# A change to a kernel

A Trainium2 kernel in Tile. Each change is traced through the code before it is run; then its result is given, and at the end why.

## The inputs

From the reference program:

~~~python
D_MODEL = 1024
BATCH = 1
SEQ = 512
DEPTH = 2
MEM_LEN = 256
MAX_POS_OFFSET = 4096
DN_HEADS = 4
DN_HEAD_DIM = 128
DN_KEY_DIM = DN_HEADS * DN_HEAD_DIM
DN_QKV_DIM = 3 * DN_KEY_DIM
DN_CONV = 4
DN_CHUNK = 64
SW_HEADS = 8
SW_HEAD_DIM = 64
SW_DIM = SW_HEADS * SW_HEAD_DIM
SW_BRANCHES = ((128, 1), (512, 4), (2048, 16))
SW_BLOCK = 128
ROPE_THETA = 10000.0
IN_SPLITS = (DN_QKV_DIM, DN_KEY_DIM, DN_HEADS, DN_HEADS, SW_DIM, SW_DIM, SW_DIM)
HYB_IN = sum(IN_SPLITS)
HYB_MIX = DN_KEY_DIM + SW_DIM
S5_GROUP = 16
S5_GROUPS = D_MODEL // S5_GROUP
S5_STATE = 64
X_HEADS = 4
X_HEAD_DIM = D_MODEL // X_HEADS
FFN_HIDDEN = -(-8 * D_MODEL // (3 * 256)) * 256
N_EVEN = (DEPTH + 1) // 2
N_ODD = DEPTH // 2
DEEPNORM_ALPHA = (2 * DEPTH) ** 0.25
DEEPNORM_BETA = (8 * DEPTH) ** -0.25
LN_EPS = 1e-5
RMS_EPS = 1e-6
kernel_name = 'hybrid_deltanet_dilated_s5_block'
~~~

The reference program's inputs, by name, type and shape:

~~~text
x: float32 [1, 512, 1024]
mem: float32 [1, 256, 1024]
positions: int32 [1, 512]
hyb_w_in: float32 [1, 1024, 3592]
dn_conv_w: float32 [1, 4, 1536]
dn_a_log: float32 [1, 4]
dn_dt_bias: float32 [1, 4]
dn_norm_g: float32 [1, 128]
hyb_w_out: float32 [1, 1024, 1024]
s5_a_re: float32 [1, 64, 64]
s5_a_im: float32 [1, 64, 64]
s5_log_dt: float32 [1, 64]
s5_b_re: float32 [1, 64, 64, 16]
s5_b_im: float32 [1, 64, 64, 16]
s5_c_re: float32 [1, 64, 16, 64]
s5_c_im: float32 [1, 64, 16, 64]
s5_d: float32 [1, 1024]
s5_glu_wo: float32 [1, 1024, 1024]
s5_glu_wg: float32 [1, 1024, 1024]
ln_mix_g: float32 [2, 1024]
ln_mix_b: float32 [2, 1024]
xq_w: float32 [2, 1024, 1024]
xk_w: float32 [2, 1024, 1024]
xv_w: float32 [2, 1024, 1024]
xo_w: float32 [2, 1024, 1024]
ln_x_g: float32 [2, 1024]
ln_x_b: float32 [2, 1024]
ffn_wg: float32 [2, 1024, 2816]
ffn_wu: float32 [2, 1024, 2816]
ffn_wd: float32 [2, 2816, 1024]
ln_ffn_g: float32 [2, 1024]
ln_ffn_b: float32 [2, 1024]
~~~

## The kernel

This version passes the check below. Parts that the changes do not touch are left out, as marked.

~~~python
import heapq
import math
from contextlib import ExitStack
from itertools import chain
import numpy as np
from concourse import bass, mybir
F32 = mybir.dt.float32
F32R = mybir.dt.float32r
I32 = mybir.dt.int32
AF = mybir.ActivationFunctionType
OP = mybir.AluOpType
AX = mybir.AxisListType
P = 128
D = 1024
S = 512
KT = D // P
NT = S // P
MEM = 256
FFN = 2816
ALPHA = float(np.float32(4 ** 0.25))
NEG = -1.0e30
TWO_PI = 2.0 * math.pi
MAGIC = 12582912.0
AHEAD = 200
KEEP = {"ps": (1, 14), "t2": (6, 10), "tiny": (3, 8)}
T2 = 13
GELU_C = math.sqrt(2.0 / math.pi)
LN_EPS = 1e-5
TAIL = 8
TRIES = 40
FILL = 1
PRE = 1
GATE = 5
STEPS = (4, 2)
LATER = 100
FFN_PARTS = ((0, 6), (6, 11))
def _cody_waite():
    parts, rest = [], TWO_PI
    for bits in (8, 10, 10):
        e = math.floor(math.log2(rest)) + 1
        q = 2.0 ** (e - bits)
        c = math.floor(rest / q) * q
        parts.append(c)
        rest -= c
    parts.append(float(np.float32(rest)))
    return parts
CW = _cody_waite()
# ... lines 48 to 62 left out
    off = 0
# ... lines 64 to 79 left out
    def __init__(self, order, name):
        self._order, self._name = order, name
    def __getattr__(self, fn):
        def call(*args, **kw):
            self._order.add([(self._name, fn, args, kw)])
        return call
class Order:
    LAT = 0.2
    LATS = {("act", "act"): 0.02, ("act", "dve"): 0.145, ("act", "pe"): 0.28, ("dve", "dve"): 0.127, ("dve", "act"): 0.2,
            ("dve", "pe"): 0.23, ("pe", "pe"): 0.0, ("pool", "dve"): 0.07, ("pool", "pool"): 0.1}
    def __init__(self, tc):
        self.tc, nc = tc, tc.nc
        self.eng = {"pe": nc.tensor, "act": nc.scalar, "dve": nc.vector, "pool": nc.gpsimd, "sp": nc.sync}
        self.ops, self.hist, self.tags, self.masks = [], {}, {}, {}
        self.bias = 0
        self.T, self.A, self.V, self.G, self.SP = (Engine(self, n) for n in ("pe", "act", "dve", "pool", "sp"))
    def either(self, *calls):
        self.add(list(calls))
    def tile(self, pool, shape, dt, name, tag, bufs):
        t = pool.tile(shape, dt, name=name, tag=tag, bufs=bufs)
        ap = t[:]
        self.tags[ap.tensor.name] = (tag, bufs)
        return t
# ... lines 103 to 134 left out
    def hit(a, b):
        return (a[0] < b[1] and b[0] < a[1]) if isinstance(a, tuple) else bool(a & b)
    @staticmethod
    def covers(a, b):
        return (a[0] <= b[0] and b[1] <= a[1]) if isinstance(a, tuple) else not (b & ~a)
# ... lines 140 to 157 left out
        for _, c in list(o.ap)[1:]:
# ... lines 159 to 169 left out
            ptr = sum(1 for k in ("bias", "scale") if hasattr(kw.get(k), "tensor")) + ("accum_out" in kw)
# ... lines 171 to 230 left out
    def scratch(self, ap):
        self.hist.setdefault(ap.tensor.name, ([], []))
# ... lines 233 to 256 left out
        free = {tag: [0.0] * b for tag, b in bufs.items()}
# ... lines 258 to 264 left out
        live, end = set(), {}
# ... lines 266 to 378 left out
    def issue(self):
        seq, prio = self.ops, [op.prio for op in self.ops]
        self.issued = self.order(seq, prio)
        with self.tc.manual_schedule():
            for op, (e, fn, args, kw, _) in self.issued:
                op.inst = getattr(self.eng[e], fn)(*args, **kw)
def _size(ap):
    n = 1
    for _, c in list(ap.ap)[1:]:
        n *= c
    return n
def _bytes(ap):
    n = 1
    for _, c in ap.ap:
        n *= c
    return n * 4
def run(steps):
    for _ in steps:
        pass
class Trunk:
    def __init__(self, tc, a, stack, dbg=None):
        self.tc, self.nc, self.a, self.dbg = tc, tc.nc, a, dbg or {}
        self.o = Order(tc)
        self.n = 0
        self.stack = stack
        pool = lambda name, bufs, **k: stack.enter_context(tc.tile_pool(name=name, bufs=bufs, **k))
        self.cp = pool("const", 1)
        self.bigp = pool("big", 16)
        self.wp = pool("w", 2)
        self.tp = pool("t", 2)
        self.ps = pool("ps", 8, space=bass.MemoryType.PSUM)
        self.dram = pool("dram", 1, space=bass.MemoryType.DRAM)
    def nm(self, s):
        self.n += 1
        return f"{s}_{self.n}"
    def big(self, dt=F32R):
        return self.o.tile(self.bigp, [P, 2048], dt, self.nm("big"), "big", 16)
    def bank(self):
        return self.o.tile(self.ps, [P, 512], F32, self.nm("ps"), "ps", 8)
    def t2(self, dt=F32):
        return self.o.tile(self.tp, [P, 512], dt, self.nm("t2"), "t2", T2)
    def tiny(self, w):
        return self.o.tile(self.tp, [P, 64], F32, self.nm("tiny"), "tiny", 8)[:, :w]
    def const(self, shape, dt=F32, name="c"):
        return self.cp.tile(shape, dt, name=self.nm(name))
    def weights(self, w, k0, n, c0, width):
        key = (w.tensor.name, k0, c0)
        if key in self.early:
            return self.early.pop(key)
        bias, self.o.bias = self.o.bias, self.o.bias - AHEAD
        res = self._load(w[k0 * P:(k0 + n) * P, c0:c0 + width].rearrange("(k p) c -> p k c", p=P), n, width)
        self.o.bias = bias
        return res
    def _load(self, view, n, w, steps=1, between=None):
        raw = self.o.tile(self.wp, [P, 1024], F32, self.nm("raw"), "raw", 2)
        hi = self.o.tile(self.wp, [P, 1024], F32R, self.nm("hi"), "hi", 4)
        lo = self.o.tile(self.wp, [P, 1024], F32R, self.nm("lo"), "lo", 4)
# ... lines 436 to 444 left out
    def mm3(self, out, l, r, first, last):
        mm = self.o.T.matmul
        mm(out, l[0], r[0], start=first, stop=False)
        mm(out, l[0], r[1], start=False, stop=False)
        mm(out, l[1], r[0], start=False, stop=last)
# ... lines 450 to 485 left out
    def gemm_tok(self, *args, **kw):
        run(self.gemm_tok_steps(*args, **kw))
# ... lines 488 to 502 left out
    def _tok_mms(self, held, tts, pss, act, nk):
        for kt, hi, lo in held:
            for tt in tts:
                self.mm3(pss[tt], act(kt, tt), (hi, lo), kt == 0, kt == nk - 1)
    def transposes(self, src, n, width=P):
        ps = self.bank()
        for k in range(n):
            self.o.T.transpose(ps[:width, k * P:(k + 1) * P], src(k), self.ident)
        return ps
    def split(self, hi, lo, src):
        self.o.A.activation(hi, src, AF.Copy)
        self.o.V.tensor_tensor(lo, src, hi.bitcast(F32), op=OP.subtract)
    def mixer0(self, fill):
        tc, nc, a = self.tc, self.nc, self.a
        V, A, G, T = self.o.V, self.o.A, self.o.G, self.o.T
        sb = self.cp
        t2, tiny = self.t2, self.tiny
        small = lambda w, name="s", dt=F32: sb.tile([P, w], dt, name=self.nm(name), bufs=1)
        w_in = a["hyb_w_in"][0]
        xTv, _, actf, actt = self.feat_view([self.big() for _ in range(4)])
        def load_x(kt):
            xn = t2()
            self.o.SP.dma_start(xn, a["x_t"][kt * P:(kt + 1) * P])
            v = xTv[kt // 2][:, kt % 2]
            self.split(v[:, 0], v[:, 1], xn)
        self.o.bias = -1000
# ... lines 529 to 532 left out
        self.o.bias = 0
        upper = small(P, "upper")
        self.o.SP.dma_start(upper, a["upper"])
        masks = sb.tile([P, 4, P], F32, name="masks")
# ... lines 537 to 540 left out
        attm = cb[:, :1280]
# ... lines 542 to 558 left out
        cosd = sb.tile([P, 4, 2, 32], F32, name="cosd")
        sind = sb.tile([P, 4, 2, 32], F32, name="sind")
# ... lines 561 to 584 left out
        V.tensor_scalar(beta, beta, 0.5, 0.5, op0=OP.mult, op1=OP.add)
        betah = small(16, "betah")
        V.tensor_scalar(betah, beta, 0.5, None, op0=OP.mult)
# ... lines 588 to 595 left out
        V.tensor_scalar(den, e, 2.0, None, op0=OP.add)
        V.reciprocal(den, den)
        s = tiny(16)
        V.tensor_tensor(s, e, den, op=OP.mult)
        s2 = tiny(16)
        V.tensor_tensor(s2, s, s, op=OP.mult)
# ... lines 602 to 606 left out
        V.tensor_tensor(pol, pol, s2, op=OP.mult)
        V.scalar_tensor_tensor(pol, pol, 1.0, s, op0=OP.add, op1=OP.mult)
        V.tensor_scalar(xa, xa, 0.0, None, op0=OP.max)
        V.scalar_tensor_tensor(pol, pol, 2.0, xa, op0=OP.mult, op1=OP.add)
# ... lines 611 to 624 left out
        def dn_sink(m, ps):
            acc = t2()
            A.activation(acc, ps, AF.Copy, scale=convw[:, 36 + m:37 + m])
            for j in (2, 1, 0):
                sh = 3 - j
                V.scalar_tensor_tensor(acc[:, sh:], ps[:, :S - sh], convw[:, j * 12 + m:j * 12 + m + 1], acc[:, sh:],
                                       op0=OP.mult, op1=OP.add)
            th = t2()
            A.activation(th, acc, AF.Tanh, scale=0.5)
            dst = (sq, sk)[m // 4][:, m % 4] if m < 8 else t2()
            V.scalar_tensor_tensor(dst, th, 1.0, acc, op0=OP.add, op1=OP.mult)
            tp = self.transposes(lambda k: dst[:, k * P:(k + 1) * P], 4)
            tv = tp.rearrange("p (t c) -> p t c", t=4)
            h = m % 4
            hs = slice(h * P, (h + 1) * P)
            if m < 8:
                src = tv
                if m >= 4:
                    src = ktok[:, :, hs]
                    A.activation(src, tv, AF.Copy)
                junk = t2()
                for tt in range(NT):
                    o = (m // 4) * 16 + tt * 4 + h
                    A.activation(junk[:, tt * P:(tt + 1) * P], src[:, tt], AF.Square, accum_out=sums[:, o:o + 1])
                mine = lambda x: v4(x)[:, :, h]
                r, s = (rk, sums[:, 16:]) if m >= 4 else (rq, sums[:, :16])
                V.tensor_scalar(mine(r), mine(s), 4.0e-6, None, op0=OP.add)
                G.tensor_tensor(mine(r), mine(r), self.mhalf[:, :4], op=OP.pow)
            else:
                bc = v4(betah)[:, :, h:h + 1].to_broadcast([P, 4, P])
                V.tensor_tensor(vbt[:, :, hs], tv, bc, op=OP.mult)
        rq, rk = small(16, "rq"), small(16, "rk")
        def project(part):
            return self.gemm_feat(w_in, part * 512, 512, actf, S, lambda m, ps: dn_sink(part * 4 + m, ps))
        run(project(1))
        LTs, Ds = four(), four()
        hsl = lambda h: slice(h * P, (h + 1) * P)
        h4 = lambda x: x.rearrange("p (h c) -> p h c", h=4)
        bc4 = lambda m: m[:, None, :].to_broadcast([P, 4, P])
        for c in range(NT):
            gB = self.bank()
            Dc = Ds[:, c]
            for h in range(4):
                o = c * 4 + h
                T.matmul(gB[:, hsl(h)], gl[:, o:o + 1].to_broadcast([P, P]), upper, start=True, stop=True)
            for h in range(4):
                o = c * 4 + h
                V.scalar_tensor_tensor(Dc[:, hsl(h)], gB[:, hsl(h)], gc[:, o:o + 1], causal, op0=OP.subtract, op1=OP.min)
            A.activation(Dc, Dc, AF.Exp)
        rb = small(16, "rb")
        V.tensor_tensor(rb, rk, beta, op=OP.mult)
        ps = self.bank()
        T.matmul(ps[:, :16], upper[:, P - 1:P].to_broadcast([P, P]), gl, start=True, stop=True)
        egl = small(16, "egl")
        A.activation(egl, ps[:, :16], AF.Exp)
        nrbg = small(16, "nrbg")
        V.scalar_tensor_tensor(nrbg, rb, -1.0, eg, op0=OP.mult, op1=OP.mult)
        scr = self.dram.tile([4, P, 512], F32, name="scr")
        scr2 = self.dram.tile([64, 1024], F32, name="scr2")
        self.o.scratch(scr[:])
        self.o.scratch(scr2[:])
        for c in range(NT):
            ts = slice(c * P, (c + 1) * P)
            rB = self.bank()
            gr = self.bank()
            for h in range(4):
                o = c * 4 + h
                T.transpose(rB[:, hsl(h)], rb[:, o:o + 1].to_broadcast([P, P]), self.ident)
                T.matmul(gr[:, hsl(h)], sk[:, h, ts], sk[:, h, ts], start=True, stop=True)
            LT, Dc = LTs[:, c], Ds[:, c]
            for h in range(4):
                o = c * 4 + h
                V.scalar_tensor_tensor(LT[:, hsl(h)], gr[:, hsl(h)], rk[:, o:o + 1], Dc[:, hsl(h)], op0=OP.mult, op1=OP.mult)
            V.tensor_tensor(LT, LT, rB, op=OP.mult)
            self.o.SP.dma_start(scr[c], LT)
            if c < NT - 1:
                ksc = tiny(4)
                V.tensor_tensor(ksc, h4(Dc)[:, :, P - 1], rk[:, c * 4:c * 4 + 4], op=OP.mult)
                V.tensor_tensor(h4(ktok[:, c]), h4(ktok[:, c]), ksc[:, :, None].to_broadcast([P, 4, P]), op=OP.mult)
        TTs = four()
        run(project(0))
# ... lines 706 to 708 left out
        for h in range(4):
            for c in range(NT):
                blocks = bass.AP(tensor=whole.tensor, offset=whole.offset + c * P * 512 + h * P,
                                 ap=[[32 * 512 + 32, 4], [512, 32], [1, 32]])
                self.o.SP.dma_start(Lc[h * 16 + c * 4:h * 16 + c * 4 + 4], blocks)
        self.o.SP.dma_start(X, a["ident"][0:32, 0:32].partition_broadcast(64))
        tmp = t2()
        for j in range(31):
            m = 31 - j
            tv = tmp[:64, :m * (j + 1)].rearrange("p (j i) -> p j i", j=m)
            V.tensor_tensor(tv, Lc[:, j, j + 1:, None].to_broadcast([64, m, j + 1]),
                            X[:, j:j + 1, :j + 1].to_broadcast([64, m, j + 1]), op=OP.mult)
            V.tensor_tensor(X[:, j + 1:, :j + 1], X[:, j + 1:, :j + 1], tv, op=OP.subtract)
        self.o.SP.dma_start(scr2, X.rearrange("p i c -> p (i c)"))
        for c in range(NT):
            ts = slice(c * P, (c + 1) * P)
            qk = self.bank()
            for h in range(4):
                T.matmul(qk[:, hsl(h)], sk[:, h, ts], sq[:, h, ts], start=True, stop=True)
            for h in range(4):
                o = c * 4 + h
                Dh = Ds[:, c, hsl(h)]
                V.scalar_tensor_tensor(Dh, qk[:, hsl(h)], rk[:, o:o + 1], Dh, op0=OP.mult, op1=OP.mult)
        self.s5_params()
        def z_sink(tt, ps):
            th = t2()
            A.activation(th, ps, AF.Tanh, scale=0.5)
            V.scalar_tensor_tensor(th, th, 1.0, ps, op0=OP.add, op1=OP.mult)
            V.scalar_tensor_tensor(h4(zgt[:, tt]), h4(th), 0.5, bc4(normg), op0=OP.mult, op1=OP.mult)
# ... lines 738 to 741 left out
        for c in range(NT):
            self.o.SP.dma_start(Xc[:, c], s2v[c])
            Xm = t2()
            V.tensor_tensor(Xm.rearrange("p (h b i) -> p h b i", h=4, b=4), Xc[:, c, :, None, :].to_broadcast([P, 4, 4, 32]),
                            bm[:, None, :, None].to_broadcast([P, 4, 4, 32]), op=OP.mult)
            tp = self.transposes(lambda h: Xm[:, hsl(h)], 4)
            A.activation(TTs[:, c], tp, AF.Copy)
            Xms.append(Xm)
        for c in range(NT):
            XT, Xm = TTs[:, c], Xms[c]
            E = t2()
            V.tensor_tensor(h4(E), h4(LTs[:, c]), bc4(level), op=OP.mult)
            yp = self.bank()
            for h in range(4):
                T.matmul(yp[:, hsl(h)], E[:, hsl(h)], Xm[:, hsl(h)], start=True, stop=True)
            Y = t2()
            A.activation(Y, yp, AF.Copy)
            xp = self.bank()
            for h in range(4):
                T.matmul(xp[:, hsl(h)], XT[:, hsl(h)], Y[:, hsl(h)], start=True, stop=True)
            xtp = self.bank()
            for h in range(4):
                T.matmul(xtp[:, hsl(h)], Y[:, hsl(h)], XT[:, hsl(h)], start=True, stop=True)
            V.tensor_tensor(Xm, Xm, xp, op=OP.subtract)
            V.tensor_tensor(XT, XT, xtp, op=OP.subtract)
        lo_, up_ = slice(0, 64), slice(64, P)
        for c in range(NT):
            LT, XT, Xm = (h4(x) for x in (LTs[:, c], TTs[:, c], Xms[c]))
            yp = self.bank()
            for h in range(4):
                T.matmul(h4(yp)[up_, h, lo_], LT[lo_, h, up_], Xm[lo_, h, lo_], start=True, stop=True)
            Y = t2()
            A.activation(h4(Y)[up_, :, lo_], h4(yp)[up_, :, lo_], AF.Copy)
            xtp = self.bank()
            for h in range(4):
                T.matmul(h4(xtp)[lo_, h, up_], h4(Y)[up_, h, lo_], XT[up_, h, up_], start=True, stop=True)
            V.tensor_scalar(XT[lo_, :, up_], h4(xtp)[lo_, :, up_], -1.0, None, op0=OP.mult)
        mixT = [self.big() for _ in range(4)]
        mixv = [x.rearrange("p (k h q c) -> p k h c q", k=2, h=2, q=4) for x in mixT]
        self.mixT = mixT
        def to_mix(n, tt, src):
            tp = self.transposes(lambda k: src[:, k * P:(k + 1) * P], 4)
            cs = slice(tt * 32, (tt + 1) * 32)
            for u in range(2):
                v = mixv[n * 2 + u]
                self.split(v[:, :, 0, cs], v[:, :, 1, cs],
                           tp[:, u * 256:(u + 1) * 256].rearrange("p (k c q) -> p k c q", k=2, q=4))
        St = None
        dn_out = []
        for c in range(NT):
            ts = slice(c * P, (c + 1) * P)
            Dc, TT = Ds[:, c], TTs[:, c]
            vb = vbt[:, c]
            if c:
                kS = self.bank()
                for h in range(4):
                    T.matmul(kS[:, hsl(h)], sk[:, h, ts], St[:, hsl(h)], start=True, stop=True)
                r = t2()
                for h in range(4):
                    o = c * 4 + h
                    V.scalar_tensor_tensor(r[:, hsl(h)], kS[:, hsl(h)], nrbg[:, o:o + 1], vb[:, hsl(h)],
                                           op0=OP.mult, op1=OP.add)
            else:
                r = vb
            vp = self.bank()
            for h in range(4):
                T.matmul(vp[:, hsl(h)], TT[:, hsl(h)], r[:, hsl(h)], start=True, stop=True)
            vn = t2()
            A.activation(vn, vp, AF.Copy)
            if c < NT - 1:
                su = self.bank()
                for h in range(4):
                    T.matmul(su[:, hsl(h)], ktok[:, c, hsl(h)], vn[:, hsl(h)], start=True, stop=True)
                Sn = t2()
                if c:
                    for h in range(4):
                        V.scalar_tensor_tensor(Sn[:, hsl(h)], St[:, hsl(h)], egl[:, c * 4 + h:c * 4 + h + 1], su[:, hsl(h)],
                                               op0=OP.mult, op1=OP.add)
                else:
                    A.activation(Sn, su, AF.Copy)
            av = self.bank()
            for h in range(4):
                T.matmul(av[:, hsl(h)], Dc[:, hsl(h)], vn[:, hsl(h)], start=True, stop=True)
            o_ = t2()
            if c:
                qS = self.bank()
                for h in range(4):
                    T.matmul(qS[:, hsl(h)], sq[:, h, ts], St[:, hsl(h)], start=True, stop=True)
                A.activation(o_, av, AF.Copy)
                for h in range(4):
                    V.scalar_tensor_tensor(o_[:, hsl(h)], qS[:, hsl(h)], eg[:, c * 4 + h:c * 4 + h + 1], o_[:, hsl(h)],
                                           op0=OP.mult, op1=OP.add)
            else:
                A.activation(o_, av, AF.Copy)
            if c < NT - 1:
                St = Sn
            ms = tiny(4)
            junk = t2()
            for h in range(4):
                A.activation(junk[:, hsl(h)], o_[:, hsl(h)], AF.Square, accum_out=ms[:, h:h + 1])
            fq = tiny(4)
            V.tensor_scalar(fq, rq[:, c * 4:c * 4 + 4], float(P ** -0.5), None, op0=OP.mult)
            V.tensor_tensor(ms, ms, fq, op=OP.mult)
            V.tensor_tensor(ms, ms, fq, op=OP.mult)
            V.tensor_scalar(ms, ms, 1.0 / P, 1.0e-6, op0=OP.mult, op1=OP.add)
            G.tensor_tensor(ms, ms, self.mhalf[:, :4], op=OP.pow)
            V.tensor_tensor(ms, ms, fq, op=OP.mult)
            dn_out.append((o_, ms))
            om = t2()
            for h in range(4):
                V.scalar_tensor_tensor(om[:, hsl(h)], o_[:, hsl(h)], ms[:, h:h + 1], zgt[:, c, hsl(h)],
                                       op0=OP.mult, op1=OP.mult)
            self.dump("mixed", om, c, 0)
            to_mix(0, c, om)
        Vt = four()
        self.gemm_tok(w_in, 0, KT, 3080, actt, NT,
                      lambda tt, ps: A.activation(Vt[:, tt], ps, AF.Copy), tail=TAIL)
        qkT = [four(), four()]
        def rope_sink(n):
            def sink(tt, ps):
                pv = ps.rearrange("p (h u f) -> p h u f", h=8, u=2)
                r1, r2 = t2(), t2()
                v1 = r1.rearrange("p (h u f) -> p h u f", h=8, u=2)
                v2 = r2.rearrange("p (h u f) -> p h u f", h=8, u=2)
                cb = cosd[:, tt].rearrange("p u f -> p (u f)")[:, None, :].to_broadcast([P, 8, 64])
                V.tensor_tensor(r1.rearrange("p (h f) -> p h f", h=8), ps.rearrange("p (h f) -> p h f", h=8), cb, op=OP.mult)
                for u in range(2):
                    V.tensor_tensor(v2[:, :, u], pv[:, :, 1 - u], sind[:, tt, u:u + 1].to_broadcast([P, 8, 32]), op=OP.mult)
                V.tensor_tensor(r1, r1, r2, op=OP.add)
                tp = self.transposes(lambda k: r1[:, k * P:(k + 1) * P], 4)
                A.activation(qkT[n][:, :, tt * P:(tt + 1) * P], tp.rearrange("p (q t) -> p q t", q=4), AF.Copy)
            return sink
        self.gemm_tok(w_in, 0, KT, 2568, actt, NT, rope_sink(1), tail=TAIL)
        self.gemm_tok(w_in, 0, KT, 2056, actt, NT, rope_sink(0), tail=TAIL)
        off = 0
        for i in range(NT):
            n = (i + 1) * P
            ov = self.bank()
            ls = tiny(8)
            for h in range(8):
                rs = slice(64 * (h % 2), 64 * (h % 2) + 64)
                sp = self.bank()
                T.matmul(sp[:, :n], qkT[0][rs, h // 2, i * P:(i + 1) * P], qkT[1][rs, h // 2, :n], start=True, stop=True)
                pm = t2()
                mx = tiny(1)
                V.tensor_tensor_reduce(pm[:, :n], sp[:, :n], attm[:, off:off + n], 1.0, NEG, OP.add, OP.max, mx)
                V.tensor_scalar(mx, mx, -0.125, None, op0=OP.mult)
                A.activation(pm[:, :n], pm[:, :n], AF.Exp, bias=mx, scale=0.125, accum_out=ls[:, h:h + 1])
                tp = self.transposes(lambda k: pm[:, k * P:(k + 1) * P], i + 1)
                pt = t2()
                if h % 2:
                    A.activation(pt[:, :n], tp[:, :n], AF.Copy)
                else:
                    V.tensor_copy(pt[:, :n], tp[:, :n])
                for k in range(i + 1):
                    T.matmul(ov[:, h * 64:(h + 1) * 64], pt[:, k * P:(k + 1) * P], Vt[:, k, h * 64:(h + 1) * 64],
                             start=(k == 0), stop=(k == i))
                if h % 2:
                    next(fill, None)
            off += n
            V.reciprocal(ls, ls)
            ob = t2()
            V.tensor_tensor(ob.rearrange("p (h c) -> p h c", h=8), ov.rearrange("p (h c) -> p h c", h=8),
                            ls[:, :, None].to_broadcast([P, 8, 64]), op=OP.mult)
            self.dump("mixed", ob, i, 512)
            to_mix(1, i, ob)
    def feat_view(self, bigs):
        vs = [b.rearrange("p (k h t) -> p k h t", k=2, h=2) for b in bigs]
        at = lambda kt: vs[kt // 2][:, kt % 2]
        act = lambda kt: (at(kt)[:, 0], at(kt)[:, 1])
        def act_tok(kt, tt):
            ts = slice(tt * P, (tt + 1) * P)
            return at(kt)[:, 0, ts], at(kt)[:, 1, ts]
        return vs, at, act, act_tok
    def residual_sinks(self, half, alpha, eps, g, b, last, after):
        V, G = self.o.V, self.o.G
        def sink(tt, ps):
            z = self.h[tt][:, half * 512:(half + 1) * 512]
            V.scalar_tensor_tensor(z, z, alpha, ps, op0=OP.mult, op1=OP.add)
            if last:
                self.norm_half(tt, half, eps, g, b, after)
        return sink
    def norm_half(self, tt, half, eps, g, b, after):
        V, G = self.o.V, self.o.G
        if half == 0:
            self.stats[tt] = self.tiny(12)
        st = self.stats[tt]
        V.bn_stats(st[:, half * 6:half * 6 + 6], self.h[tt][:, half * 512:(half + 1) * 512])
        if half == 0:
            return
        mv = self.tiny(3)
        V.bn_aggr(mv[:, 0:2], st.rearrange("p (n c) -> p n c", n=2))
        V.tensor_scalar(mv[:, 2:3], mv[:, 1:2], eps, None, op0=OP.add)
        G.tensor_tensor(mv[:, 2:3], mv[:, 2:3], self.mhalf[:, :1], op=OP.pow)
        for n in range(2):
            x = self.h[tt][:, n * 512:(n + 1) * 512]
            V.scalar_tensor_tensor(x, x, mv[:, 0:1], g[n], op0=OP.subtract, op1=OP.mult)
            if self.hp is not None and self.hp_open:
                y = self.hp[n].rearrange("p (q k c) -> p k q c", k=4, c=32)[:, tt]
                V.scalar_tensor_tensor(y, x.rearrange("p (q c) -> p q c", c=32), mv[:, 2:3],
                                       b[n].rearrange("p (q c) -> p q c", c=32), op0=OP.mult, op1=OP.add)
                continue
            V.scalar_tensor_tensor(x, x, mv[:, 2:3], b[n], op0=OP.mult, op1=OP.add)
            after(tt, n, x)
    def norm_rows(self, gname, bname, layer):
        res = []
        for nme in (gname, bname):
            r = [self.t2(), self.t2()]
            for n in range(2):
                self.o.SP.dma_start(r[n], self.a[nme][layer, n * 512:(n + 1) * 512].partition_broadcast(P))
            res.append(r)
        return res
    def to_feat(self, vs):
        return lambda tt, n, x: self.block_to_feat(vs, n, slice(tt * P, (tt + 1) * P), x)
    def block_to_feat(self, vs, n, ts, x):
        tp = self.transposes(lambda k: x[:, k * P:(k + 1) * P], 4)
        for u in range(2):
            v = vs[n * 2 + u]
            self.split(v[:, :, 0, ts], v[:, :, 1, ts], tp[:, u * 256:(u + 1) * 256].rearrange("p (k t) -> p k t", k=2))
    def mix_out0(self):
        a = self.a
# ... lines 963 to 967 left out
        _, _, _, act_tok = self.feat_view(self.mixT)
        self.hT = [self.big() for _ in range(4)]
        vs, _, _, _ = self.feat_view(self.hT)
        g, b = self.norm_rows("ln_mix_g", "ln_mix_b", 0)
        for half in range(2):
            sink = self.residual_sinks(half, ALPHA, LN_EPS, g, b, True, self.to_feat(vs))
            self.gemm_tok(a["hyb_w_out"][0], 0, KT, half * 512, act_tok, NT, sink, tail=TAIL)
    def mem_k(self, layer):
        a = self.a
        mv = [self.big().rearrange("p (k h t) -> p k h t", k=4, h=2) for _ in range(2)]
        self.memT = lambda kt, ts=slice(0, MEM): (mv[kt // 4][:, kt % 4, 0, ts], mv[kt // 4][:, kt % 4, 1, ts])
        for mt in range(2):
            for n in range(2):
                xn = self.t2()
                k2 = slice(mt * 2, mt * 2 + 2)
                xv = xn.rearrange("p (k t) -> p k t", k=2)
                self.o.SP.dma_start(xv, a["mem_t"][(n * 4 + mt * 2) * P:(n * 4 + mt * 2 + 2) * P].rearrange("(k p) t -> p k t", p=P))
                self.split(mv[n][:, k2, 0], mv[n][:, k2, 1], xv)
        kT = [self.big().rearrange("p (m h t) -> p m h t", m=4, h=2) for _ in range(2)]
        self.kT = lambda m: (kT[m // 4][:, m % 4, 0], kT[m // 4][:, m % 4, 1])
        yield
        yield from self.gemm_feat(a["xk_w"][layer], 0, D, self.memT, MEM,
                                  lambda m, ps: self.split(*self.kT(m), ps[:, :MEM]))
    def mem_v(self, layer):
        a = self.a
        vv = [self.big().rearrange("p (h c) -> p h c", h=2) for _ in range(2)]
        self.vv = lambda mt, cs: (vv[mt][:, 0, cs], vv[mt][:, 1, cs])
        act = lambda kt, mt: self.memT(kt, slice(mt * P, (mt + 1) * P))
        for half in range(2):
            cs = slice(half * 512, half * 512 + 512)
            yield from self.gemm_tok_steps(a["xv_w"][layer], 0, KT, half * 512, act, 2,
                                           lambda mt, ps: self.split(*self.vv(mt, cs), ps), tail=TAIL)
    def xattn(self, layer):
        a = self.a
        V, A, G, T = self.o.V, self.o.A, self.o.G, self.o.T
        _, _, hact, _ = self.feat_view(self.hT)
        _, qat, _, qtok = self.feat_view([self.big() for _ in range(4)])
        pv, _, pact, _ = self.feat_view([self.big() for _ in range(4)])
        _, oat, _, otok = self.feat_view([self.big() for _ in range(4)])
        def head(h):
            for tp in range(2):
                sp = self.bank()
                for u in range(2):
                    for k in range(2):
                        m = h * 2 + k
                        self.mm3(sp[:, u * MEM:(u + 1) * MEM], qtok(m, tp * 2 + u), self.kT(m),
                                 k == 0, k == 1)
                mx = self.tiny(2)
                V.tensor_reduce(mx, sp.rearrange("p (u c) -> p u c", u=2), axis=AX.X, op=OP.max)
                V.tensor_scalar(mx, mx, -0.0625, None, op0=OP.mult)
                pm = self.t2()
                ls = self.tiny(2)
                for u in range(2):
                    A.activation(pm[:, u * MEM:(u + 1) * MEM], sp[:, u * MEM:(u + 1) * MEM], AF.Exp, bias=mx[:, u:u + 1],
                                 scale=0.0625, accum_out=ls[:, u:u + 1])
                V.reciprocal(ls, ls)
                p2 = pm.rearrange("p (u c) -> p u c", u=2)
                V.tensor_tensor(p2, p2, ls[:, :, None].to_broadcast([P, 2, MEM]), op=OP.mult)
                tr = self.transposes(lambda k: pm[:, (k % 2) * MEM + (k // 2) * P:(k % 2) * MEM + (k // 2 + 1) * P], 4)
                dst = pv[h][:, :, :, tp * 256:(tp + 1) * 256]
                self.split(dst[:, :, 0], dst[:, :, 1], tr.rearrange("p (k t) -> p k t", k=2))
            for m in (2 * h, 2 * h + 1):
                po = self.bank()
                for mt in range(2):
                    cs = slice(m * P, (m + 1) * P)
                    self.mm3(po, self.vv(mt, cs), pact(h * 2 + mt), mt == 0, mt == 1)
                self.split(oat(m)[:, 0], oat(m)[:, 1], po)
        def q_sink(m, ps):
            self.split(qat(m)[:, 0], qat(m)[:, 1], ps)
            if m % 2:
                head(m // 2)
        run(self.gemm_feat(a["xq_w"][layer], 0, D, hact, S, q_sink, early=2))
        self.hT = [self.big() for _ in range(4)]
        vs, _, _, _ = self.feat_view(self.hT)
        g, b = self.norm_rows("ln_x_g", "ln_x_b", layer)
        for half in range(2):
            sink = self.residual_sinks(half, ALPHA, LN_EPS, g, b, True, self.to_feat(vs))
            self.gemm_tok(a["xo_w"][layer], 0, KT, half * 512, otok, NT, sink, tail=TAIL)
    def ffn(self, layer, after, fill=iter(())):
        a = self.a
        V, A = self.o.V, self.o.A
        wg, wu, wd = a["ffn_wg"][layer], a["ffn_wu"][layer], a["ffn_wd"][layer]
        _, _, hact, _ = self.feat_view(self.hT)
        g, b = self.norm_rows("ln_ffn_g", "ln_ffn_b", layer)
        for part, (b0, b1) in enumerate(FFN_PARTS):
            nm = (b1 - b0) * 2
            _, hat, _, htok = self.feat_view([self.big() for _ in range(nm // 2)])
            def sink(m, pg, pu):
                th, sg = self.t2(), self.t2()
                A.activation(th, pg, AF.Tanh, scale=0.5)
                V.scalar_tensor_tensor(sg, th, 1.0, pg, op0=OP.add, op1=OP.mult)
                V.tensor_tensor(sg, sg, pu, op=OP.mult)
                self.split(hat(m)[:, 0], hat(m)[:, 1], sg)
            for cb in range(b0, b1):
                pss = [self.bank() for _ in range(4)]
                early = cb == 0
                ws = {}
                for hs in ([slice(0, S // 2), slice(S // 2, S)] if early else [slice(0, S)]):
                    for kh in range(2):
                        for n, w in enumerate((wg, wu)):
# ... lines 1068 to 1070 left out
                            for k in range(4):
                                x = hact(kh * 4 + k)
                                for m in range(2):
                                    cs = slice(m * P, (m + 1) * P)
                                    self.mm3(pss[n * 2 + m][:, hs], (hi[:, k, cs], lo[:, k, cs]), (x[0][:, hs], x[1][:, hs]),
                                             kh == 0 and k == 0, kh == 1 and k == 3)
                for m in range(2):
                    sink((cb - b0) * 2 + m, pss[m], pss[2 + m])
                next(fill, None)
            last = part == len(FFN_PARTS) - 1
            for half in range(2):
                rs = self.residual_sinks(half, 2 * ALPHA if part == 0 else 1.0, 4 * LN_EPS, g, b, last, after)
                self.gemm_tok(wd, b0 * 2, nm, half * 512, htok, NT, rs, tail=TAIL)
    def to_out(self):
        out = self.a["out"][0].rearrange("(p k) d -> k p d", k=4)
        def after(tt, n, x):
            self.o.SP.dma_start(out[tt][:, n * 512:(n + 1) * 512], x)
        return after
    def s5_params(self):
        a = self.a
        V, A, G, T = self.o.V, self.o.A, self.o.G, self.o.T
# ... lines 1092 to 1098 left out
        V.tensor_tensor(lam, are, dt, op=OP.mult)
        V.tensor_tensor(th, aim, dt, op=OP.mult)
        r = self.reduced(th, lambda: self.tiny(32))
        self.sincos(r, c_, s_, lambda x: x, lambda: self.tiny(32))
        A.activation(sh, r, AF.Sin, scale=0.5)
        r4 = self.tiny(32)
        V.tensor_scalar(r4, r, 4.0, None, op0=OP.mult)
# ... lines 1106 to 1108 left out
        self.rho4 = self.const([P, 32], name="rho4")
        A.activation(tm, lam, AF.Tanh, scale=0.5)
        V.tensor_scalar(mg, tm, -1.0, 1.0, op0=OP.mult, op1=OP.add)
        V.reciprocal(mg, mg)
        V.scalar_tensor_tensor(em, tm, 2.0, mg, op0=OP.mult, op1=OP.mult)
        V.tensor_scalar(er, em, 1.0, None, op0=OP.add)
        V.tensor_tensor(mg, er, er, op=OP.mult)
        V.tensor_tensor(self.rho4, mg, mg, op=OP.mult)
# ... lines 1117 to 1120 left out
        V.tensor_tensor(pr(1), er, c_, op=OP.mult)
        V.tensor_tensor(pi(1), er, s_, op=OP.mult)
        def cmul(orr, oi, x, y, u, v):
            t = self.tiny(64)
            t1, t3 = t[:, :32], t[:, 32:64]
            V.tensor_tensor(t1, x, u, op=OP.mult)
            V.tensor_tensor(t3, y, v, op=OP.mult)
            V.tensor_tensor(orr, t1, t3, op=OP.subtract)
            t = self.tiny(64)
            t1, t3 = t[:, :32], t[:, 32:64]
            V.tensor_tensor(t1, x, v, op=OP.mult)
            V.tensor_tensor(t3, y, u, op=OP.mult)
            V.tensor_tensor(oi, t1, t3, op=OP.add)
        for k in range(2, 5):
            cmul(pr(k), pi(k), pr(k - 1), pi(k - 1), pr(1), pi(1))
        V.tensor_tensor(tm, sh, sh, op=OP.mult)
        V.scalar_tensor_tensor(tm, tm, -2.0, er, op0=OP.mult, op1=OP.mult)
        V.tensor_tensor(xr, tm, em, op=OP.add)
        V.tensor_tensor(mg, are, are, op=OP.mult)
        V.tensor_tensor(tm, aim, aim, op=OP.mult)
        V.tensor_tensor(mg, mg, tm, op=OP.add)
        V.reciprocal(mg, mg)
        V.tensor_tensor(ur, are, mg, op=OP.mult)
# ... lines 1144 to 1151 left out
    def s5_tables(self):
        a = self.a
        V, A, G, T = self.o.V, self.o.A, self.o.G, self.o.T
        self.s5m = self.dram.tile([8, P, 4096], F32, name="s5m")
        self.o.scratch(self.s5m[:])
        self.o.bias = LATER
        keep = [self.big(F32) for _ in range(2)]
        kp = lambda n: keep[n // 4][:, (n % 4) * 512:(n % 4 + 1) * 512]
# ... lines 1160 to 1165 left out
        def cgrow(dst, m, mul, cnt):
            tx, ty = self.t2(), self.t2()
            x = tx[:, :32 * cnt].rearrange("p (q c) -> p q c", q=32)
            y = ty[:, :32 * cnt].rearrange("p (q c) -> p q c", q=32)
            b = [z.to_broadcast([P, 32, cnt]) for z in mul]
            src = [d[:, :, 0:cnt] for d in dst]
            V.tensor_tensor(x, src[0], b[0], op=OP.mult)
            V.tensor_tensor(y, src[1], b[1], op=OP.mult)
            V.tensor_tensor(dst[0][:, :, m:m + cnt], x, y, op=OP.subtract)
            V.tensor_tensor(x, src[0], b[1], op=OP.mult)
            V.tensor_tensor(y, src[1], b[0], op=OP.mult)
            V.tensor_tensor(dst[1][:, :, m:m + cnt], x, y, op=OP.add)
# ... lines 1178 to 1211 left out
        B = [kp(3 + n).rearrange("p (q h) -> p q h", q=32) for n in range(2)]
        C = [kp(5 + n).rearrange("p (q h) -> p q h", q=32) for n in range(2)]
# ... lines 1214 to 1296 left out
        self.o.bias = 0
    def s5(self, fill):
        a = self.a
        V, A, G, T = self.o.V, self.o.A, self.o.G, self.o.T
        _, gat, _, gtok = self.feat_view([self.big() for _ in range(4)])
        for b in range(8):
# ... lines 1303 to 1311 left out
            U = self.t2()
# ... lines 1313 to 1328 left out
            def turned(v, w):
                z = self.t2()
                G.memset(w4(z)[:, :, 0:1], 0.0)
                V.tensor_tensor(w4(z)[:, :, 1:], w4(v)[:, :, 0:P - 1], w4(w)[:, :, 0:P - 1], op=OP.mult)
                return z
# ... lines 1334 to 1360 left out
    def glu_gate(self, gtok, half):
        self.gate = {}
        def sink(tt, ps):
            self.gate[tt] = self.t2()
            self.o.A.activation(self.gate[tt], ps, AF.Tanh, scale=0.25)
        return self.gemm_tok_steps(self.a["s5_glu_wg"][0], 0, KT, half * 512, gtok, NT, sink, tail=0 if half == 0 else TAIL)
    def glu(self, gtok):
        a = self.a
        V, A = self.o.V, self.o.A
        self.hT = [self.big() for _ in range(4)]
        vs, _, _, _ = self.feat_view(self.hT)
        after = self.to_feat(vs)
# ... lines 1373 to 1377 left out
            def osink(tt, ps):
                z = self.h[tt][:, half * 512:(half + 1) * 512]
                t = self.gate[tt]
                V.scalar_tensor_tensor(t, t, 1.0, ps, op0=OP.add, op1=OP.mult)
                r3 = lambda x: x.rearrange("p (q c) -> p q c", c=32)
                V.scalar_tensor_tensor(r3(z), hpv[half][:, tt], 4 * ALPHA, r3(t), op0=OP.mult, op1=OP.add)
                self.norm_half(tt, half, 16 * LN_EPS, g, b, after)
# ... lines 1385 to 1387 left out
    def exp(self, out, x, w):
        V = self.o.V
# ... lines 1390 to 1392 left out
        V.tensor_scalar(n, n, MAGIC, None, op0=OP.subtract)
# ... lines 1394 to 1398 left out
        e = self.o.tile(self.tp, [P, 64], I32, self.nm("tiny"), "tiny", 8)[:, :w]
        V.tensor_scalar(e, n, 127.0, 8388608.0, op0=OP.add, op1=OP.mult)
        V.scalar_tensor_tensor(out, q, 1.0, e.bitcast(F32), op0=OP.add, op1=OP.mult)
    def reduced(self, ang, tmp):
        V = self.o.V
        k = tmp()
        V.tensor_scalar(k, ang, 1.0 / TWO_PI, MAGIC, op0=OP.mult, op1=OP.add)
        V.tensor_scalar(k, k, MAGIC, None, op0=OP.subtract)
        r = tmp()
        V.scalar_tensor_tensor(r, k, -CW[0], ang, op0=OP.mult, op1=OP.add)
        for c in CW[1:]:
            V.scalar_tensor_tensor(r, k, -c, r, op0=OP.mult, op1=OP.add)
        V.tensor_scalar(r, r, 3.1415925, -3.1415925, op0=OP.min, op1=OP.max)
        return r
    def sincos(self, r, cos_out, sin_out, view, tmp):
        A = self.o.A
        A.activation(sin_out, view(r), AF.Sin)
        m = tmp()
        self.o.V.scalar_tensor_tensor(m, r, -1.0, r, op0=OP.mult, op1=OP.max)
        A.activation(cos_out, view(m), AF.Sin, scale=-1.0, bias=self.halfpi)
    def build(self):
        self.setup()
        k = self.mem_k(0)
        self.mixer0(k)
        run(k)
        self.mix_out0()
        run(self.mem_v(0))
        self.xattn(0)
        tables = self.s5_tables()
        self.hp, self.hp_open = [self.big(F32) for _ in range(2)], True
        self.ffn(0, None, tables)
        self.hp_open = False
        run(tables)
        kv = chain(self.mem_k(1), self.mem_v(1))
        for _ in range(PRE):
            next(kv)
        gtok = self.s5(kv)
        self.glu(gtok)
        self.xattn(1)
        self.ffn(1, self.to_out())
        self.o.issue()
    def dump(self, name, tile_, tt, c0):
        if name in self.dbg:
            self.o.SP.dma_start(self.dbg[name][tt * P:(tt + 1) * P, c0:c0 + tile_.shape[1]], tile_)
    def setup(self):
        nc = self.nc
        self.stats, self.hp, self.early = {}, None, {}
        self.ident = self.const([P, P], name="ident")
# ... lines 1447 to 1455 left out
_PLAIN = ["x", "hyb_w_in", "dn_a_log", "dn_dt_bias", "dn_norm_g", "hyb_w_out", "s5_glu_wo", "s5_glu_wg",
# ... lines 1457 to 1473 left out
def kernel(**inputs):
# ... lines 1475 to 1479 left out
    for name, arr in layouts({n: np.asarray(x) for n, x in inputs.items()}).items():
        arrays[f"in_{name}_dram"] = arr
        aps[name] = nc.dram_tensor(f"in_{name}_dram", arr.shape, mybir.dt.from_np(arr.dtype), kind="ExternalInput").ap()
    aps["out"] = nc.dram_tensor("out_0_dram", (1, S, D), F32, kind="ExternalOutput").ap()
# ... lines 1484 to 1488 left out
~~~

## The check

Each version is built for the chip and then run in the instruction-level simulator with its race detector on. The run must end, and the outputs must be finite and agree with the reference within bounds. A version can fail by a data race, a semaphore race, a deadlock, NaN or inf, wrong values, a read of memory that it has not written, or a refusal by the build. The simulator fills memory that was never written with NaN and refuses most reads of bytes that still belong to an earlier tile. Tile gives a tile its slot at its first write; tiles of one tag take their slots in the order in which the code first writes them, while other ready work may be reordered; a deadlock over slots is found when the kernel is built. The race detector takes semaphore waits and drains, with what follows from them, as order. Queue order serves between TensorE's matmuls and transposes, except in the row-tile case below; on another engine it does not order a compute instruction's write after an earlier compute instruction's read, whatever the distance. It also counts as data races, when nothing orders them, two engines on one PSUM bank and 32-partition quadrant, reads included; two matmuls from different row tiles of one tiling mode into one bank and quadrant; and two Pool instructions in which different Q7 cores both read or both write the same 16 partitions, the cores being counted from each operand's start partition. A wait on an engine's compute instruction covers its earlier compute instructions. Most reads of SBUF or PSUM bytes last written under another tensor's name are refused, padding included.

## Change 1, to the kernel above

~~~diff
--- before.py
+++ after.py
@@ -878,33 +878,45 @@
             n = (i + 1) * P
             ov = self.bank()
             ls = tiny(8)
-            for h in range(8):
-                rs = slice(64 * (h % 2), 64 * (h % 2) + 64)
-                sp = self.bank()
-                T.matmul(sp[:, :n], qkT[0][rs, h // 2, i * P:(i + 1) * P], qkT[1][rs, h // 2, :n], start=True, stop=True)
-                pm = t2()
-                mx = tiny(1)
-                V.tensor_tensor_reduce(pm[:, :n], sp[:, :n], attm[:, off:off + n], 1.0, NEG, OP.add, OP.max, mx)
-                V.tensor_scalar(mx, mx, -0.125, None, op0=OP.mult)
-                A.activation(pm[:, :n], pm[:, :n], AF.Exp, bias=mx, scale=0.125, accum_out=ls[:, h:h + 1])
-                tp = self.transposes(lambda k: pm[:, k * P:(k + 1) * P], i + 1)
-                pt = t2()
-                if h % 2:
-                    A.activation(pt[:, :n], tp[:, :n], AF.Copy)
-                else:
-                    V.tensor_copy(pt[:, :n], tp[:, :n])
+            for hp in range(4):
+                pts = []
+                sps = [self.bank() for _ in range(2)]
+                for u in range(2):
+                    rs = slice(64 * u, 64 * u + 64)
+                    T.matmul(sps[u][:, :n], qkT[0][rs, hp, i * P:(i + 1) * P], qkT[1][rs, hp, :n], start=True, stop=True)
+                for u in range(2):
+                    h, sp = hp * 2 + u, sps[u]
+                    pm = t2()
+                    mx = tiny(1)
+                    V.tensor_tensor_reduce(pm[:, :n], sp[:, :n], attm[:, off:off + n], 1.0, NEG, OP.add, OP.max, mx)
+                    V.tensor_scalar(mx, mx, -0.125, None, op0=OP.mult)
+                    A.activation(pm[:, :n], pm[:, :n], AF.Exp, bias=mx, scale=0.125, accum_out=ls[:, h:h + 1])
+                    tp = self.transposes(lambda k: pm[:, k * P:(k + 1) * P], i + 1)
+                    pt = t2()
+                    if u:
+                        A.activation(pt[:, :n], tp[:, :n], AF.Copy)
+                    else:
+                        V.tensor_copy(pt[:, :n], tp[:, :n])
+                    pts.append(pt)
                 for k in range(i + 1):
-                    T.matmul(ov[:, h * 64:(h + 1) * 64], pt[:, k * P:(k + 1) * P], Vt[:, k, h * 64:(h + 1) * 64],
-                             start=(k == 0), stop=(k == i))
-                if h % 2:
-                    next(fill, None)
+                    for u in range(2):
+                        h = hp * 2 + u
+                        T.matmul(ov[u * 64:(u + 1) * 64, hsl(hp)], Vt[:, k, h * 64:(h + 1) * 64], pts[u][:, k * P:(k + 1) * P],
+                                 start=(k == 0), stop=(k == i))
+                next(fill, None)
             off += n
             V.reciprocal(ls, ls)
+            lw8 = t2()
+            A.activation(lw8.rearrange("p (h c) -> p h c", h=8), ls[:, :, None].to_broadcast([P, 8, 64]), AF.Copy)
+            rl = self.transposes(lambda k: lw8[:, hsl(k)], 4)
             ob = t2()
-            V.tensor_tensor(ob.rearrange("p (h c) -> p h c", h=8), ov.rearrange("p (h c) -> p h c", h=8),
-                            ls[:, :, None].to_broadcast([P, 8, 64]), op=OP.mult)
-            self.dump("mixed", ob, i, 512)
-            to_mix(1, i, ob)
+            A.activation(ob, rl, AF.Copy)
+            V.tensor_tensor(ob, ov, ob, op=OP.mult)
+            cs = slice(i * 32, (i + 1) * 32)
+            for u in range(2):
+                v = mixv[2 + u]
+                self.split(v[:, :, 0, cs], v[:, :, 1, cs],
+                           ob[:, u * 256:(u + 1) * 256].rearrange("p (k c q) -> p k c q", k=2, q=4))
     def feat_view(self, bigs):
         vs = [b.rearrange("p (k h t) -> p k h t", k=2, h=2) for b in bigs]
         at = lambda kt: vs[kt // 2][:, kt % 2]
~~~

### Trace

1. The hunk, in order.
 - Scores: `for h in range(8)` becomes `for hp in range(4)`. Two banks `sps` (tag "ps", 8 slots) are taken together and two K=64 matmuls fill them.
 - Softmax per `u`: `pm`, `pt` (tag "t2", 13 slots) and `mx` (tag "tiny", 8 slots). `pts` keeps both `pt`.
 - Value product: the operands are swapped. The output is now `ov[u*64:(u+1)*64, hsl(hp)]`, with the k loop outside the u loop.
 - `next(fill, None)` comes once per `hp`.
 - Normalisation: `lw8` (t2), its transposes into `rl` (ps), `ob` (t2), and a product with `ov`.
 - `self.dump` and `to_mix(1, i, ob)` go. Two `split` calls into `mixv[2]` and `mixv[3]` take their place.

2. Scores. At i=0, hp=0, u=0 reads `qkT[0][0:64, 0, 0:128]` and `qkT[1][0:64, 0, :128]`; u=1 reads partitions 64 to 127. The removed code had `rs = slice(64*(h%2), ...)` and `h // 2`; with h=2hp+u these give the same slices. At i=3, hp=3, n=512, so each output is one 2 KiB bank. Can the two row tiles collide? They are in one tiling mode and may run together, but `sps = [self.bank() for _ in range(2)]` are two simultaneously live tiles of whole-bank size. They have different banks, which closes it. An older user of either bank has readers that the slot release waits on.

3. Softmax. `mx`, `pm` and `ls[:, h:h+1]` are written exactly as before with h=0..7. The mask slice `attm[:, off:off+n]` runs through off=0, 128, 384, 768 and ends at 1280, its width. `pt` is written on columns :n and read on k*P for k≤i, so it is read only where written. At i=0 the unwritten columns 128 to 511 of `pt` are never touched.

4. Value product, shapes. `lhsT` is `Vt[:, k, h*64:(h+1)*64]`, K=128 keys and M=64 features. `rhs` is `pts[u][:, k*P:(k+1)*P]`, K=128 keys and N=128 queries. `lhsT.T @ rhs` is [64 features, 128 queries], matching the destination. Both operands start at partition 0. The output starts at partition 0 or 64, which are legal column tile positions. Both tensors were matmul operands before with their roles exchanged. The line that defines `four` is left out, so its dtype is not printed, but the pair of dtypes meeting in the matmul is unchanged.

5. Written bits. With i=3, hp=0 the program order is k=0,u=0 (start), k=0,u=1 (start), k=1,u=0 (add), k=1,u=1 (add), up to k=3. Does the second start wipe the first group's bits, so that k=1,u=0 overwrites? The Trainium skill's PSUM page says `first_mm` clears bits over the 2 KiB bank times the 32-partition quadrants written, and that groups in different quadrants are independent. The u=0 group owns quadrants 0 and 1, the u=1 group quadrants 2 and 3. Neither start reaches the other, so k=1,u=0 still adds.

6. Between pairs, hp=1's starts clear bits on columns 0 to 127 of both halves. In program order hp=0 has ended with k=i by then, and its data stays. Could the kernel's own `Order` move hp=1's start before hp=0's last add? Its `order` and `region` are left out in part or whole. The printed calls give hp=1's product later inputs (its own `pts`), while each half of hp=0 needs only one `pt`, ready for all k together. The old code had eight groups in one bank with the same question between neighbouring columns. Nothing printed makes the new order less safe, though this remains an unseen part.

7. Row tile race in `ov`: every product uses all 128 rows, so no two different row tiles write it. The u=0 and u=1 column tiles touch disjoint quadrants. TensorE queue order serves between successive k.

8. Does `ov` get read only when complete? hp=0..3 cover columns 0 to 511, and u=0,1 cover partitions 0 to 127. `V.tensor_tensor(ob, ov, ob, op=OP.mult)` is the only reader, over the full tile. All of its 128×512 elements have been written.

9. Layout of `ov`. Partition p=u*64+c, column hp*128+q holds feature (2hp+u)*64+c = hp*128+p for query q. The removed `to_mix` transposed `src[:, k*P:(k+1)*P]` into `tp[:, k*P:(k+1)*P]`, whose partition p is feature k*128+p and whose column is the query. The layouts coincide with k=hp.

10. Normaliser. `lw8[q, h*64+c] = ls[q,h]`. Transposing block k gives `rl[p, k*128+q] = lw8[q, k*128+p] = ls[q, 2k+p//64]`. For p=70, k=1 that is `ls[q,3]`; `ov` there holds head 2·1+1=3. The denominators match their heads. `V.reciprocal(ls, ls)` precedes the copy in the dependence chain.

11. Operand legality. `lw8` is a ScalarE copy from SBUF with a zero-step last input dimension and a dense 512-element output of shape [P,8,64]; a read may repeat elements. `ob` is a ScalarE read of PSUM into SBUF. The multiply has one PSUM tensor and one SBUF tensor, so the limit of one PSUM input for VectorE is kept. Its output equals its SBUF input element for element, so nothing is overwritten before its own read. `rl` and `ov` are separate live banks, so ScalarE on `rl` does not meet TensorE on `ov`.

12. Splits. `v[:, :, 0, cs]` from "p (k h q c) -> p k h c q" has shape [128,2,32,4]. The source `ob[:, u*256:(u+1)*256]` as (k c q) has shape [128,2,32,4] with 256 elements. `mixv[2+u]` equals `mixv[n*2+u]` at n=1, and `cs` is `slice(i*32,(i+1)*32)`, as in `to_mix` with tt=i. The subtract now has two SBUF inputs, `ob` and `hi`, both starting at partition 0 and so in one quadrant. That avoids the different-quadrant hang case of the Trainium skill's VectorE page.

13. Slots, t2. Program order per pair is pm0, pt0, pm1, pt1, then the products. `pm0` is free after its transposes, so at most three are held by a pair, against one or two before. With `lw8` and `ob` at the block's end the peak stays far below 13. `mem_k` takes one `xn` at a time before its first yield. No slot cycle appears.

14. Slots, ps. In program order the most this code holds is `ov`, `sps[0]`, `sps[1]`; `tp` for u=0 comes after `sps[0]` was read, making `ov`, `sps[1]`, `tp`. That is three live, one more than the old `ov` and `sp`. The fill's `gemm_feat` is partly left out, so whether it keeps banks across a yield is not visible. Four kept banks would give seven, within eight. The end needs `ov` and `rl`, as before with `ov` and `tp`.

15. Tiny slots: `ls` plus a short-lived `mx` for each head, the same count and order. `next(fill, None)` is still called 4 × 4 = 16 times. The removed `dump` acts only if "mixed" is in `self.dbg`. `hsl` and `mixv` are defined earlier in `mixer0`; `hp` is a local integer, distinct from `self.hp`.

16. Weighing. The layout, heads, denominators, operands and slots all close. The riskiest new access is the interleaved accumulation `start=(k == 0)` into both halves of `ov`; `ov[u * 64:(u + 1) * 64, ...]` closes it by keeping the groups in separate quadrants. The remaining doubt is the unseen scheduler lines and the fill's banks. The forecast is a pass.

Verdict before the run: it passes the check (chance of passing: 80 in 100).

### Result

The version passed the check. It also gave the right result on a Trainium2 chip.

## Why change 1 passed

A near version was refused by the build:

~~~text
AssertionError: matmul: the stationary operand (lhsT) lowers to [[64, 128], [1, 2], [0, 64]], which must be a [K, M] pattern with exactly one free dimension (got 3 dims including the partition dim); slice or rearrange lhsT so its free dims merge (the compiler back end: "RHS AP can only have one free dimension")
  line 1497, in kernel: Trunk(tc, aps, stack).build()
  line 1451, in build: self.o.issue()
  line 384, in issue: op.inst = getattr(self.eng[e], fn)(*args, **kw)
~~~

From that version to this one:

~~~diff
--- before.py
+++ after.py
@@ -907,7 +907,7 @@
             off += n
             V.reciprocal(ls, ls)
-            rl = self.bank()
-            for hp in range(4):
-                T.transpose(rl[:, hsl(hp)], ls[:, 2 * hp:2 * hp + 2, None].to_broadcast([P, 2, 64]), self.ident)
+            lw8 = t2()
+            A.activation(lw8.rearrange("p (h c) -> p h c", h=8), ls[:, :, None].to_broadcast([P, 8, 64]), AF.Copy)
+            rl = self.transposes(lambda k: lw8[:, hsl(k)], 4)
             ob = t2()
             A.activation(ob, rl, AF.Copy)
~~~

The easiest place to break is the normaliser. With features on the partitions of `ov`, the 1/sum of heads 2hp and 2hp+1 must be spread over 64 rows each. The near version gave `ls[:, 2 * hp:2 * hp + 2, None].to_broadcast([P, 2, 64])` straight to `T.transpose`. The build lowered it to `[[64, 128], [1, 2], [0, 64]]`: after the partition dimension come step 1 count 2 and step 0 count 64, which cannot merge. The rule that decides comes from the message: a stationary operand has exactly one free dimension. Repetition alone is not the fault, since the passing code transposes `rb[:, o:o + 1].to_broadcast([P, P])`, with one step-0 dimension.

Here ScalarE writes the repetition into `lw8`, and `self.transposes(lambda k: lw8[:, hsl(k)], 4)` reads 128 adjacent columns, one free dimension. Row p of block k is then 1/sum of head 2k + p//64, the head `ov` holds there.

The interleaved starts in `ov` are safe by the PSUM page: `first_mm` clears only the quadrants written, and `ov[u * 64:(u + 1) * 64, hsl(hp)]` keeps the two groups in quadrants 0 and 1 against 2 and 3.

The trace in hindsight. The forecast was right. Steps 5, 9 and 10 carried it: quadrants, layout and heads. Step 11 tested the ScalarE and VectorE operands but never the stationary operand of the new transposes, the point on which the near version was refused.

Step 14 is false in "as before with `ov` and `tp`": in the removed ending `ob` was computed from `ov` before `to_mix` took its bank, so `ov` was no longer needed; now `rl` is filled while `ov` still waits for its read. Two banks of eight still fit.

Steps 6 and 14 rested on left-out lines, the scheduler and the fill's banks. The result settles that this build finds no slot deadlock and that its issued order gives right values, in the simulator and on the chip.

To carry over. When a change feeds a broadcast view to a transpose or matmul as the stationary operand, write out its pattern: after the partition dimension it must merge into one free dimension, otherwise slice or rearrange it so that it does, or write it out to a tile first, as `lw8` is here.
